# Gated-linear-attention epilogue: gating on the Vector engine, normalised heads written straight into the output operand, and the hi/lo split of the last head moved into the next phase

A Trainium2 kernel in Tile, reviewed for correctness before it was run.

## The reference

~~~python
import jax, jax.numpy as jnp
from jax import lax
import numpy as np
D_MODEL = 2048
BATCH = 1
SEQ = 256
DEPTH = 1
N_META = 16
BLOCK = 128
PAD = BLOCK - N_META
EPS = 1e-6
MASK_VALUE = -1e30
FOX_HEADS = 8
FOX_HEAD_DIM = D_MODEL // 16
FOX_WIDTH = FOX_HEADS * FOX_HEAD_DIM
GLA_HEADS = 4
GLA_KEY_WIDTH = D_MODEL // 2
GLA_VAL_WIDTH = D_MODEL
GLA_DK = GLA_KEY_WIDTH // GLA_HEADS
GLA_DV = GLA_VAL_WIDTH // GLA_HEADS
GLA_RANK = 16
GLA_TAU = 16.0
GLA_CHUNK = 64
D_FF = 4 * D_MODEL
SPLITS = (FOX_WIDTH, FOX_WIDTH, FOX_WIDTH, FOX_HEADS,
          GLA_KEY_WIDTH, GLA_KEY_WIDTH, GLA_VAL_WIDTH, GLA_VAL_WIDTH, GLA_RANK,
          D_MODEL, D_MODEL)
D_IN_PROJ = 3 * FOX_WIDTH + FOX_HEADS + 2 * GLA_KEY_WIDTH + 2 * GLA_VAL_WIDTH + GLA_RANK + 2 * D_MODEL
kernel_name = "fox_gla_gated_hybrid_block"
def rmsnorm(x, g):
    xf = x.astype(jnp.float32)
    y = xf * lax.rsqrt(jnp.mean(xf * xf, axis=-1, keepdims=True) + EPS)
    return (y * g.astype(jnp.float32)).astype(x.dtype)
def split_heads(t, h):
    b, l, _ = t.shape
    return t.reshape(b, l, h, -1).transpose(0, 2, 1, 3)
def forgetting_attention(q, k, v, f_logit, b_forget):
    B, L, _ = q.shape
    Lp = L + PAD
    pad4 = ((0, 0), (0, 0), (PAD, 0), (0, 0))
    qh = jnp.pad(split_heads(q, FOX_HEADS), pad4)
    kh = jnp.pad(split_heads(k, FOX_HEADS), pad4)
    vh = jnp.pad(split_heads(v, FOX_HEADS), pad4)
    log_f = jax.nn.log_sigmoid((f_logit + b_forget).astype(jnp.float32))
    log_f = jnp.pad(log_f.transpose(0, 2, 1), ((0, 0), (0, 0), (PAD, 0)))
    c = jnp.cumsum(log_f, axis=-1)
    scale = FOX_HEAD_DIM ** -0.5
    pos = np.arange(Lp)
    outs = []
    for i in range(Lp // BLOCK):
        q0, q1 = i * BLOCK, (i + 1) * BLOCK
        s = jnp.einsum('bhqd,bhkd->bhqk', qh[:, :, q0:q1], kh[:, :, :q1],
                       preferred_element_type=jnp.float32) * scale
        s = s + c[:, :, q0:q1, None] - c[:, :, None, :q1]
        mask = (pos[None, :q1] <= pos[q0:q1, None]) & (pos[None, :q1] >= PAD)
        s = jnp.where(mask, s, MASK_VALUE)
        p = jax.nn.softmax(s, axis=-1)
        outs.append(jnp.einsum('bhqk,bhkd->bhqd', p.astype(vh.dtype), vh[:, :, :q1]))
    o = jnp.concatenate(outs, axis=2)[:, :, PAD:]
    return o.transpose(0, 2, 1, 3).reshape(B, L, FOX_WIDTH)
def gated_linear_attention(q, k, v, g):
    B, L, _ = q.shape
    Lp = L + PAD
    N, C = Lp // GLA_CHUNK, GLA_CHUNK
    def chunks(t):
        t = jnp.pad(t.astype(jnp.float32), ((0, 0), (PAD, 0), (0, 0)))
        return t.reshape(B, N, C, GLA_HEADS, -1).transpose(0, 3, 1, 2, 4)
    qc = chunks(q) * (GLA_DK ** -0.5)
    kc, vc, gc = chunks(k), chunks(v), chunks(g)
    b = jnp.cumsum(gc, axis=3)
    b_last = b[:, :, :, -1:]
    q_dec = qc * jnp.exp(b)
    k_inv = kc * jnp.exp(-b)
    k_end = kc * jnp.exp(b_last - b)
    causal = np.tril(np.ones((C, C), dtype=bool))
    a = jnp.where(causal, jnp.einsum('bhnck,bhnsk->bhncs', q_dec, k_inv), 0.0)
    o_intra = jnp.einsum('bhncs,bhnsv->bhncv', a, vc)
    def step(S, inp):
        qd, ke, vv, dl = inp
        o = jnp.einsum('bhck,bhkv->bhcv', qd, S)
        S = S * dl[..., None] + jnp.einsum('bhck,bhcv->bhkv', ke, vv)
        return S, o
    S0 = jnp.zeros((B, GLA_HEADS, GLA_DK, GLA_DV), jnp.float32)
    xs = (jnp.moveaxis(q_dec, 2, 0), jnp.moveaxis(k_end, 2, 0), jnp.moveaxis(vc, 2, 0),
          jnp.moveaxis(jnp.exp(b_last[:, :, :, 0]), 2, 0))
    _, o_inter = lax.scan(step, S0, xs)
    o = o_intra + jnp.moveaxis(o_inter, 0, 2)
    return o.transpose(0, 2, 3, 1, 4).reshape(B, Lp, GLA_VAL_WIDTH)[:, PAD:]
def head_rmsnorm(o, g):
    B, L, _ = o.shape
    oh = o.reshape(B, L, GLA_HEADS, GLA_DV)
    oh = oh * lax.rsqrt(jnp.mean(oh * oh, axis=-1, keepdims=True) + EPS)
    return oh.reshape(B, L, GLA_VAL_WIDTH) * g.astype(jnp.float32)
def hybrid_mixer(xn, w_in, b_forget, w_alpha2, b_alpha, gla_norm_g, w_o_fox, w_o_gla, w_out):
    proj = xn @ w_in
    split_points = np.cumsum(SPLITS)[:-1].tolist()
    (fq, fk, fv, ff, gq, gk, gv, gr, ga, gate_fox, gate_gla) = jnp.split(proj, split_points, axis=-1)
    o_fox = forgetting_attention(fq, fk, fv, ff, b_forget)
    g_log = jax.nn.log_sigmoid((ga @ w_alpha2 + b_alpha).astype(jnp.float32)) / GLA_TAU
    o_gla = gated_linear_attention(gq, gk, gv, g_log)
    o_gla = (head_rmsnorm(o_gla, gla_norm_g) * jax.nn.silu(gr.astype(jnp.float32))).astype(xn.dtype)
    y = jax.nn.sigmoid(gate_fox) * (o_fox @ w_o_fox) + jax.nn.sigmoid(gate_gla) * (o_gla @ w_o_gla)
    return y @ w_out
def squared_relu_mlp(xn, w1, w2):
    return jnp.square(jax.nn.relu(xn @ w1)) @ w2
def setup_inputs(seed: int = 0) -> dict:
    key = jax.random.key(seed)
    ks = jax.random.split(key, 16)
    nrm = lambda k, shape, fan_in: jax.random.normal(k, shape, jnp.float32) * (fan_in ** -0.5)
    gain = lambda k, shape: 1.0 + 0.02 * jax.random.normal(k, shape, jnp.float32)
    return {
        "x": jax.random.normal(ks[0], (BATCH, SEQ, D_MODEL), jnp.float32),
        "meta_tokens": jax.random.normal(ks[1], (N_META, D_MODEL), jnp.float32),
        "norm_mix_g": gain(ks[2], (DEPTH, D_MODEL)),
        "w_in": nrm(ks[3], (DEPTH, D_MODEL, D_IN_PROJ), D_MODEL),
        "b_forget": jax.random.uniform(ks[4], (DEPTH, FOX_HEADS), jnp.float32, 1.0, 5.0),
        "w_alpha2": nrm(ks[5], (DEPTH, GLA_RANK, GLA_KEY_WIDTH), GLA_RANK),
        "b_alpha": 0.01 * jax.random.normal(ks[6], (DEPTH, GLA_KEY_WIDTH), jnp.float32),
        "gla_norm_g": gain(ks[7], (DEPTH, GLA_VAL_WIDTH)),
        "w_o_fox": nrm(ks[8], (DEPTH, FOX_WIDTH, D_MODEL), FOX_WIDTH),
        "w_o_gla": nrm(ks[9], (DEPTH, GLA_VAL_WIDTH, D_MODEL), GLA_VAL_WIDTH),
        "w_out": nrm(ks[10], (DEPTH, D_MODEL, D_MODEL), D_MODEL),
        "norm_mlp_g": gain(ks[11], (DEPTH, D_MODEL)),
        "w_ff1": nrm(ks[12], (DEPTH, D_MODEL, D_FF), D_MODEL),
        "w_ff2": nrm(ks[13], (DEPTH, D_FF, D_MODEL), D_FF),
        "final_norm_g": gain(ks[14], (D_MODEL,)),
    }
def reference(x, meta_tokens, norm_mix_g, w_in, b_forget, w_alpha2, b_alpha, gla_norm_g,
              w_o_fox, w_o_gla, w_out, norm_mlp_g, w_ff1, w_ff2, final_norm_g):
    B = x.shape[0]
    meta = jnp.broadcast_to(meta_tokens[None].astype(x.dtype), (B, N_META, D_MODEL))
    h = jnp.concatenate([meta, x], axis=1)
    for l in range(DEPTH):
        h = h + hybrid_mixer(rmsnorm(h, norm_mix_g[l]), w_in[l], b_forget[l], w_alpha2[l],
                             b_alpha[l], gla_norm_g[l], w_o_fox[l], w_o_gla[l], w_out[l])
        h = h + squared_relu_mlp(rmsnorm(h, norm_mlp_g[l]), w_ff1[l], w_ff2[l])
    return rmsnorm(h, final_norm_g)[:, N_META:]
_drawn_inputs = setup_inputs
def setup_inputs(seed=0):
    import zlib
    import numpy as np
    out = dict(_drawn_inputs(seed))
    spreads = {}
    factors = {'norm_mix_g': 3.667,
     'b_alpha': 8.0,
     'gla_norm_g': 8.0,
     'norm_mlp_g': 11.643,
     'final_norm_g': 7.759}
    for name, (base, spread) in spreads.items():
        noise = np.random.default_rng([zlib.crc32(name.encode()), seed]).standard_normal(out[name].shape)
        drawn = base * np.exp(spread * noise) if base else spread * noise
        out[name] = __import__('jax').numpy.asarray(drawn.astype(out[name].dtype))
    for name, factor in factors.items():
        out[name] = (out[name] * factor).astype(out[name].dtype)
    return out
~~~

## The kernel before

This version passed the check below.

Parts that the change does not touch are left out, as marked.

~~~python
from contextlib import ExitStack
import concourse.bass as bass
import concourse.tile as tile
from concourse import mybir
from concourse._compat import with_exitstack
F32 = mybir.dt.float32
F32R = mybir.dt.float32r
BF16 = mybir.dt.bfloat16
I32 = mybir.dt.int32
AF = mybir.ActivationFunctionType
ALU = mybir.AluOpType
AX = mybir.AxisListType
PSUM = bass.MemoryType.PSUM
P = 128
D = 2048
KT = D // P
NM = 16
NT = 256
NA = NM + NT
EPS = 1e-6
FOX_H, FOX_D = 8, 128
GLA_H, GLA_DK, GLA_DV = 4, 256, 512
C = 64
R = (NM + C - 1, NM + 3 * C - 1, 2 * P - 1)
G1, G2 = P - NM, 2 * P - NM
Q = NT + (NT - G1) + NM
STACK = ((0, 0, 0), (16, 0, 0), (64, 1, 0), (96, 0, 1))
D_FF = 8192
NG = 4
MASKED = -1e30
BIG = 3.0e38
RAW = 5
NL = 4
SQ = 32
O_FQ, O_FK, O_FV, O_FF = 0, 1024, 2048, 3072
O_GQ, O_GK, O_GV, O_GR = 3080, 4104, 5128, 7176
O_GA, O_GF, O_GG = 9224, 9240, 11288
def stream():
    s = []
    for h in range(GLA_H):
        gates = [("in", O_GR + 512 * h + 128 * i, 0) for i in range(4)]
        keys = [("in", O_GK + 256 * h + 128 * i, 0) for i in range(2)]
# ... lines 43 to 55 left out
    for g in range(NG):
        s += [("ff1", 2048 * g + 128 * j, 0) for j in range(KT)]
        s += [("ff2", 128 * j, 2048 * g) for j in range(KT)]
    return s
@with_exitstack
def trunk(ctx: ExitStack, tc: tile.TileContext, hT, w_small, w_all, consts, w_alpha2, out):
    nc = tc.nc
    serial = [0]
    def nm(s):
        serial[0] += 1
        return f"{s}_{serial[0]}"
    const = ctx.enter_context(tc.tile_pool(name="const", bufs=1))
    keep = ctx.enter_context(tc.tile_pool(name="keep", bufs=1))
    wp = ctx.enter_context(tc.tile_pool(name="wp", bufs=5))
    tmp = ctx.enter_context(tc.tile_pool(name="tmp", bufs=2))
    dram = ctx.enter_context(tc.tile_pool(name="dram", bufs=1, space=bass.MemoryType.DRAM))
    pg = ctx.enter_context(tc.tile_pool(name="pg", bufs=3, space=PSUM))
    px = ctx.enter_context(tc.tile_pool(name="px", bufs=5, space=PSUM))
    cum = ExitStack()
    lin = cum.enter_context(tc.tile_pool(name="lin", bufs=1))
    def bank(pool, s):
        return pool.tile([P, 512], F32, tag="bank", name=nm(s))
    pin = tc.keep_in_program_order
    waiting = []
    def later(n, fn):
        waiting.append([n, fn])
    def issued():
# ... lines 83 to 91 left out
    HK = KT // 2
    def pair():
        return wp.tile([P, HK, 2, P], F32R, tag="wt", name=nm("wt"))
    def weight_half(c, i, hi=None):
        raw = wp.tile([P, HK * P], F32, tag="raw", name=nm("raw"), bufs=RAW)
        both = pair()
        lo = both[:, :, 1, :]
        if hi is None:
            hi = both[:, :, 0, :]
        def step(k0, n):
            k = slice(k0, k0 + n)
            cols = slice(k0 * P, (k0 + n) * P)
            nc.sync.dma_start(raw[:, cols], w_all[c][:, i * HK * P + cols.start : i * HK * P + cols.stop])
            r = raw.rearrange("p (k m) -> p k m", m=P)[:, k, :]
            nc.scalar.copy(hi[:, k, :], r)
            nc.vector.tensor_tensor(lo[:, k, :], r, hi[:, k, :].bitcast(F32), op=ALU.subtract)
        return hi, lo, step
    def next_weights(keep_hi=None):
        c = chunk[0]
        chunk[0] += 1
        parts = []
        for i in range(2):
            hi, lo, step = weight_half(c, i, None if keep_hi is None else keep_hi[:, HK * i : HK * (i + 1), :])
            step(0, HK)
            parts.append((hi, lo))
        return lambda k: (parts[k // HK][0][:, k % HK, :], parts[k // HK][1][:, k % HK, :])
    def mac2(ps, hi, lo, x, first, last):
        nc.tensor.matmul(ps, hi, x, start=first, stop=False)
        nc.tensor.matmul(ps[:, 0:NT], lo, x[:, 0, :], start=False, stop=last)
    def gemm2(w, x, k0=0, nk=KT):
        ps = bank(pg, "ps")
        for k in range(nk):
            hi, lo = w(k0 + k)
            mac2(ps, hi, lo, x[k], k == 0, k == nk - 1)
        issued()
        return ps
    def gemm_all(w, x, n=NA):
        ps = bank(pg, "psa")
        for k in range(KT):
            hi, lo = w(k)
            nc.tensor.matmul(ps[:, 0:n], hi, x[:, k, 0, :], start=(k == 0), stop=False)
            nc.tensor.matmul(ps[:, 0:n], lo, x[:, k, 0, :], start=False, stop=False)
            nc.tensor.matmul(ps[:, 0:n], hi, x[:, k, 1, :], start=False, stop=(k == KT - 1))
        issued()
        return ps
    evicted = [None]
    def total(ps, t=None):
        b = tmp.tile([P, NT], F32, tag="evb", name=nm("evb"))
        nc.scalar.copy(b, ps[:, NT:512])
        if t is None:
            t = tmp.tile([P, NT], F32, tag="evt", name=nm("evt"), bufs=4)
        evicted[0] = nc.vector.tensor_tensor(t, ps[:, 0:NT], b, op=ALU.add)
        return t
    def split_to(dst_hi, dst_lo, src):
        nc.scalar.copy(dst_hi, src)
        nc.vector.tensor_tensor(dst_lo, src, dst_hi.bitcast(F32), op=ALU.subtract)
    def split(pool, tag, src, bufs=None):
        kw = {} if bufs is None else {"bufs": bufs}
        hi = pool.tile(list(src.shape), F32R, tag=tag + "h", name=nm(tag + "h"), **kw)
        lo = pool.tile(list(src.shape), F32R, tag=tag + "l", name=nm(tag + "l"), **kw)
        split_to(hi, lo, src)
        return hi, lo
    def three(out, lhs, rhs, first, last):
        nc.tensor.matmul(out, lhs[0], rhs[0], start=first, stop=False)
        nc.tensor.matmul(out, lhs[0], rhs[1], start=False, stop=False)
        nc.tensor.matmul(out, lhs[1], rhs[0], start=False, stop=last)
    ones = const.tile([P, NA], F32, name="ones")
    nc.vector.memset(ones, 1.0)
    ones_r = const.tile([P, P], F32R, name="ones_r")
    nc.scalar.copy(ones_r, ones[:, 0:P])
    def root(sums, n, scale, room=None):
        if room is None:
            room = [tmp.tile([P, 3], F32, tag=t, name=nm(t))[:, 0:n] for t in ("rv", "ry", "ri", "rr")]
        v, y, i, r = room
        i = i.bitcast(I32)
        nc.vector.tensor_scalar(v, sums, scale, EPS, op0=ALU.mult, op1=ALU.add)
        nc.vector.tensor_scalar(i, v.bitcast(I32), 1, None, op0=ALU.logical_shift_right)
        nc.vector.tensor_scalar(y.bitcast(I32), i, -1.0, 1597463007.0, op0=ALU.mult, op1=ALU.add)
        for _ in range(3):
            nc.vector.tensor_tensor(r, y, y, op=ALU.mult)
            nc.vector.scalar_tensor_tensor(r, r, -0.5, v, op0=ALU.mult, op1=ALU.mult)
            nc.vector.scalar_tensor_tensor(y, r, 1.5, y, op0=ALU.add, op1=ALU.mult)
        return y
    def token_sums(ps, parts, tiles):
        for c, t in enumerate(tiles):
            for i, p in enumerate(parts):
                nc.tensor.matmul(ps[:, c : c + 1], p[:, t : t + P], ones[:, 0:1], start=(i == 0),
                                 stop=(i == len(parts) - 1))
    def spread(ps, y, tiles, n):
        d = tmp.tile([P, NA], F32, tag="diag", name=nm("diag"), bufs=1)[:, 0:n]
        done = 0
        for c, t in enumerate(tiles):
            nc.vector.tensor_scalar(d[:, done : t + P], ident[:, done - t :], y[:, c : c + 1], None,
                                    op0=ALU.mult)
            done = t + P
        nc.tensor.matmul(ps[:, 0:n], ones[:, 0:P], d, start=True, stop=True)
    def operand(pool, name, size, places, tag):
        t = pool.tile([P, size], F32R, tag=tag, name=nm(name))
        rows = []
        for at, gap in places:
            both = t[:, at : at + 2 * gap].rearrange("p (o t) -> p o t", t=gap) if at + 2 * gap <= size else None
            rows.append(both[:, :, 0:NT])
        return rows
    S1, S2 = 10264, 8244
    AT_S1 = [(40 + 512 * k, NT) for k in range(KT)]
    AT_S2 = [(16 + 512 * k, NT) for k in range(KT)]
    h = keep.tile([P, KT, NA + 3], F32, name="h")
    x = keep.tile([P, S1], F32R, tag="s1", name="x")
    x = x[:, 24 : 24 + 640 * KT].rearrange("p (k o t) -> p k o t", o=2, t=320)[:, :, :, 0:NA]
    xt = [x[:, k, :, NM:NA] for k in range(KT)]
    cons = const.tile([P, 426], F32, name="cons")
    eps = cons[:, 425:426]
    nc.vector.memset(eps, EPS)
    ident, scan = cons[:, 0:P], cons[:, P : P + NA]
    ggn, ba, bf = cons[:, 400:416], cons[:, 416:424], cons[:, 424:425]
    room = keep.tile([P, KT * 2 * NT], F32, tag="s2", name="room")
    at_room = [0]
    def take(*shape):
# ... lines 210 to 214 left out
        if len(shape) == 2:
            ap = ap.rearrange("p (a b) -> p a b", b=shape[1])
        return ap
    wsm = take(KT, 40)
    wa2 = take(1024)
    nc.gpsimd.memset(wa2, 0.0)
    def gain(i, k):
        return h[:, k, NA + i : NA + i + 1]
    NF = 7
    warm = bank(px, "warm")
# ... lines 225 to 232 left out
    def first_weights(c0, n, k0):
        raw = wp.tile([P, HK * P], F32, tag="raw", name=nm("raw"), bufs=RAW)
        both = pair()[:, 0 : 2 * n].rearrange("p (c k) o m -> p c k o m", k=2)
        hi, lo = both[:, :, :, 0, :], both[:, :, :, 1, :]
        r = raw[:, 0 : 2 * n * P].rearrange("p (c k m) -> p c k m", k=2, m=P)
        def load(k, nk):
            rows = w_all[c0 : c0 + n, :, (k0 + k) * P : (k0 + k + nk) * P]
            pin(nc.sync.dma_start(r[:, :, k : k + nk, :], rows.rearrange("c p (k m) -> p c k m", m=P)))
        def cut(k, nk, at):
            ks = slice(k, k + nk)
            at(nc.scalar.copy(hi[:, :, ks, :], r[:, :, ks, :]))
            at(nc.vector.tensor_tensor(lo[:, :, ks, :], r[:, :, ks, :], hi[:, :, ks, :].bitcast(F32),
                                       op=ALU.subtract))
        return hi, lo, load, cut
    def load_h(eng, k0, n):
        pin(eng.dma_start(h[:, k0 : k0 + n, :], hT[:, k0 : k0 + n, :]))
# ... lines 249 to 254 left out
    def load_stage(s):
        stages[s] = [first_weights(c0, n, 2 * s) for c0, n in ((0, 4), (4, 3))]
        for k in range(2) if s < 2 else (0,):
            if s == 1:
                load_h(nc.sync, 2 + k, 1)
            for hi, lo, load, cut in stages[s]:
                load(k, 1 if s < 2 else 2)
            if s == k == 0:
# ... lines 263 to 270 left out
    for s in range(KT // 2):
# ... lines 272 to 275 left out
        for kk in range(2):
            k = 2 * s + kk
            at = pin if s < 2 else lambda ins: ins
            if k == 0:
                at(nc.vector.tensor_scalar(x[:, k, 0, :], h[:, k, 0:NA], gain(0, k), None, op0=ALU.mult))
            else:
                at(nc.scalar.activation(x[:, k, 0, :], h[:, k, 0:NA], AF.Identity, scale=gain(0, k)))
            at(nc.vector.scalar_tensor_tensor(x[:, k, 1, :], h[:, k, 0:NA], gain(0, k),
                                              x[:, k, 0, :].bitcast(F32), op0=ALU.mult, op1=ALU.subtract))
            for hi, lo, load, cut in (wa, wb):
                if s < 2:
                    cut(kk, 1, at)
                elif kk == 0:
                    cut(0, 2, at)
            at = [(w[0][:, c, kk, :], w[1][:, c, kk, :]) for w, n in ((wa, 4), (wb, 3)) for c in range(n)]
            st, sp = k == 0, k == KT - 1
            for c, (hi, lo) in enumerate(at):
                ps = first_ps[c]
                if c < NF - 1:
                    nc.tensor.matmul(ps, hi, x[:, k, :, NM:NA], start=st, stop=False)
                else:
                    nc.tensor.matmul(ps[:, 0:NA], hi, x[:, k, 0, :], start=st, stop=False)
                    nc.tensor.matmul(ps[:, 0:NA], hi, x[:, k, 1, :], start=False, stop=False)
            for c, (hi, lo) in enumerate(at):
                ps = first_ps[c]
                if c < NF - 1:
                    nc.tensor.matmul(ps[:, 0:NT], lo, x[:, k, 0, NM:NA], start=False, stop=sp)
                else:
                    nc.tensor.matmul(ps[:, 0:NA], lo, x[:, k, 0, :], start=False, stop=sp)
        if s % 2:
            square(s // 2)
# ... lines 307 to 326 left out
    rb = keep.tile([P, NA], F32, tag="rb", name="rb")
# ... lines 328 to 337 left out
    stack = lin.tile([P, 1024], F32R, name="stack_w"), lin.tile([P, NA], F32R, name="stack_g")
    decay += [lin.tile([P, 2, Q + NA], F32, name=f"decay{i}") for i in range(2, GLA_H)]
# ... lines 340 to 349 left out
    def decays(hd):
# ... lines 351 to 354 left out
        for i in range(2):
# ... lines 356 to 360 left out
            nc.vector.tensor_scalar(zm[:, i, :], z, b, 0.0, op0=ALU.add, op1=ALU.min)
        nc.scalar.activation(za, za, AF.Exp, scale=-1.0)
        nc.scalar.activation(za, za, AF.Ln, bias=1.0)
        nc.vector.tensor_tensor(zm, zm, za, op=ALU.subtract)
        for i in range(2):
            nc.vector.tensor_tensor_scan(za[:, i, :], ones, zm[:, i, :], 0.0, op0=ALU.mult, op1=ALU.add)
        ref = tmp.tile([P, 2, 3], F32, tag="ref", name=nm("ref"))
        neg = tmp.tile([P, 2, 3], F32, tag="neg", name=nm("neg"))
        nc.vector.tensor_scalar(ref[:, :, 0:2], za[:, :, R[0] : R[1] + 1 : R[1] - R[0]], 1.0 / 16.0, None, op0=ALU.mult)
        nc.vector.tensor_scalar(ref[:, :, 2:3], za[:, :, R[2] : R[2] + 1], 1.0 / 16.0, None, op0=ALU.mult)
        nc.vector.tensor_scalar(neg, ref, -1.0, None, op0=ALU.mult)
        at = 0
        for n, g in ((NT, 0), (NT - G1, 1), (NM, 2)):
            for i in range(2):
                nc.scalar.activation(decay[hd][:, i, at : at + n], za[:, i, NA - n :], AF.Exp, scale=1.0 / 16.0,
                                     bias=neg[:, i, g : g + 1])
            at += n
        for g in range(3):
            t = slice(P * g, min(P * (g + 1), NA))
            for i in range(2):
                nc.scalar.activation(decay[hd][:, i, Q + t.start : Q + t.stop], za[:, i, t], AF.Exp, scale=-1.0 / 16.0,
                                     bias=ref[:, i, g : g + 1])
    fdram = dram.tile([1, FOX_H * NA], F32, name="fdram")
    def forget():
# ... lines 385 to 387 left out
        nc.vector.tensor_scalar(fm, fl, bf[32:40, :], 0.0, op0=ALU.add, op1=ALU.min)
        nc.scalar.activation(fa, fa, AF.Exp, scale=-1.0)
        nc.scalar.activation(fa, fa, AF.Ln, bias=1.0)
        nc.vector.tensor_tensor(fm, fm, fa, op=ALU.subtract)
        nc.vector.tensor_tensor_scan(fc, ones[32:40, :], fm, 0.0, op0=ALU.mult, op1=ALU.subtract)
        nc.gpsimd.dma_start(fdram.rearrange("o (h t) -> (o h) t", t=NA), fc)
    og_box = []
    def og_tile():
        if not og_box:
            og_box.append(operand(keep, "og", S2, AT_S2, "s2"))
        return og_box[0]
    def gla_gates(ts):
        sg = att.tile([P, 4, NT], F32, tag="sg", name=nm("sg"))
        for i in range(4):
            t = ts[i] if ts else total(gemm2(next_weights(), xt))
            nc.vector.tensor_tensor(t, t, rbt, op=ALU.mult)
            nc.scalar.activation(sg[:, i, :], t, AF.Sigmoid)
            nc.vector.tensor_tensor(sg[:, i, :], sg[:, i, :], t, op=ALU.mult)
        return sg
    def padded(pool, name, cols, dtype=F32):
        t = pool.tile([P, cols], dtype, name=name)
        nc.gpsimd.memset(t if dtype == F32 else t.bitcast(F32), 0.0)
        return t
    at0 = lin.tile([P, NT], F32, name="at0")
    at2 = padded(lin, "at2", SQ, F32R)
    at2f = lin.tile([P, SQ], F32, name="at2f")
    v0 = [lin.tile([P, GLA_DV], F32R, name=n) for n in ("v0h", "v0l")]
# ... lines 415 to 421 left out
    def gla_head(hd, sg, ready=None):
        ki = att.tile([P, 2, NA], F32, tag="ki", name=nm("ki"))
        q0 = ready[0] if ready else att.tile([P, 2, NT], F32, tag="qd", name=nm("qd"))
        q1 = att.tile([P, 2, NT - G1], F32, tag="q1", name=nm("q1"))
        q2 = att.tile([P, 2, NM], F32, tag="q2", name=nm("q2"))
        k2 = att.tile([P, 2, 2, NM], F32, tag="k2", name=nm("k2"))
# ... lines 428 to 438 left out
        nc.vector.tensor_tensor(q0, q0, e[:, :, 0:NT], op=ALU.mult)
        st = {}
        at1 = att.tile([P, NT - G1], F32, tag="at1", name=nm("at1"))
        def scores():
# ... lines 443 to 449 left out
            nc.scalar.copy(at1, p1)
            f = at2f[0:SQ]
            nc.vector.tensor_tensor(f.rearrange("p (j q) -> p j q", q=NM), p2.unsqueeze(1).to_broadcast([SQ, 2, NM]),
                                    diag[0:SQ].rearrange("p (j q) -> p j q", q=NM), op=ALU.mult)
            nc.scalar.copy(at2[0:SQ], f)
            nc.vector.tensor_tensor(at2[SQ : 2 * SQ], f, at2[0:SQ].bitcast(F32), op=ALU.subtract)
            nc.scalar.copy(at2[2 * SQ : 3 * SQ], f)
            for ap, n, base in ((at0[:, 0:G1], G1, NM), (at1[:, 0:P], P, 0)):
                nc.gpsimd.affine_select(ap, ap, pattern=[[1, n]], compare_op=ALU.is_ge, fill=0.0, base=base,
                                        channel_multiplier=-1)
        v1 = att.tile([P, GLA_DV], F32, tag="v1", name=nm("v1"))
        vT = att.tile([P, 8, 4, SQ], F32, tag="vT", name=nm("vT"))
        vE = att.tile([P, 4 * NM], F32, tag="vE", name=nm("vE"))
        def move():
            rows = dram.tile([2 * P, 4 * P], F32, tag="rows", name=nm("rows"), bufs=2)
            ends = dram.tile([P, 4 * NM], F32, tag="ends", name=nm("ends"), bufs=2)
            nc.gpsimd.dma_start(rows.rearrange("(g p) e -> p g e", p=P), vT.rearrange("p (g j) c s -> p g (j c s)", j=4))
            nc.gpsimd.dma_start(ends, vE)
            moved = st["moved"] = att.tile([P, 2, 4, 4, SQ], F32, tag="oT", name=nm("moved"))
            src = rows.rearrange("(b d) (j e) -> j d b e", d=SQ, e=P)
            for j in range(4):
                nc.gpsimd.dma_start(moved[SQ * j : SQ * (j + 1)].rearrange("p g i c s -> p (g i) (c s)"), src[j])
            moved = st["last"] = att.tile([P, 2, 4, SQ], F32, tag="last", name=nm("last"))
            src = ends.rearrange("(b d) (j e) -> j d b e", d=SQ, e=SQ)
            for j in range(2):
                for q in range(3):
                    nc.gpsimd.dma_start(moved[SQ * q : SQ * (q + 1), j], src[j])
        def turn():
            turned = att.tile([P, GLA_DV + 2 * P], F32, tag="vT", name=nm("turned"))
            for g, dst in ((0, turned), (1, v1)):
                for c in range(4):
                    nc.vector.transpose(dst[:, P * c : P * (c + 1)], st["moved"][:, g, :, c, :])
            n, low = 3 * SQ, slice(2 * SQ, 3 * SQ)
            end = turned[:, GLA_DV:]
            nc.vector.transpose(end[0:n], st["last"][0:n].rearrange("p j i s -> p (j i s)"))
            nc.scalar.copy(v2[0:n], end[0:n])
            nc.vector.tensor_tensor(v2[low], end[low], v2[low].bitcast(F32), op=ALU.subtract)
            split_to(*v0, turned[:, 0:GLA_DV])
        later(5, scores)
        for i in range(4):
            ps = gemm_all(next_weights(), x)
            nc.vector.tensor_tensor(vT[:, :, i, :], ps[:, 0 : 2 * P].rearrange("p (j s) -> p j s", s=SQ),
                                    rb[:, 0 : 2 * P].rearrange("p (j s) -> p j s", s=SQ), op=ALU.mult)
            nc.vector.tensor_tensor(vE[:, NM * i : NM * (i + 1)], ps[:, 2 * P : NA], rb[:, 2 * P :], op=ALU.mult)
        move()
        def outputs():
            with tc.issue_after(evicted[0].ins):
                turn()
            oT = st["oT"] = att.tile([P, 4, NT], F32, tag="oT", name=nm("oT"))
            a0 = split(att, "a0", at0)
            so = st["so"] = take(4, NT) if hd == 0 else att.tile([P, 4, NT], F32, tag="vT", name=nm("so"))
            po = [bank(px, "po").rearrange("p (j t) -> p j t", t=NT) for _ in range(2)]
            for c in range(4):
                three(po[c // 2][:, c % 2, :], [e[:, P * c : P * (c + 1)] for e in v0], a0, c % 2 == 0, False)
            for i, pj in enumerate(po):
                nc.tensor.matmul(pj[:, :, G2:], v2[:, P * i : P * (i + 1)], at2, start=False, stop=False)
            for i, pj in enumerate(po):
                for j in range(2):
                    v = slice(P * (2 * i + j), P * (2 * i + j + 1))
                    nc.tensor.matmul(pj[:, j, G1:], v1[:, v], at1, start=False, stop=(j == 1))
                nc.scalar.copy(oT[:, 2 * i : 2 * i + 2, :], pj)
                nc.scalar.activation(so[:, 2 * i : 2 * i + 2, :], pj, AF.Square)
            nc.gpsimd.tensor_tensor(so[:, 0:2, :], so[:, 0:2, :], so[:, 2:4, :], op=ALU.add)
            nc.gpsimd.tensor_tensor(so[:, 0, :], so[:, 0, :], so[:, 1, :], op=ALU.add)
            if "sg" in st:
                gated()
            st["sq"] = split(att, "a0", so[:, 0, :])
        def sums():
            pr = bank(px, "pr")[:, 0:NT]
            for i in range(2):
                nc.tensor.matmul(pr, ones_r, st["sq"][i], start=(i == 0), stop=(i == 1))
            st["y"] = root(pr, NT, 1.0 / GLA_DV, [st["so"][:, i, :] for i in (1, 2, 3, 3)])
            if "sg" in st:
                factor()
        def gated():
            nc.gpsimd.tensor_tensor(st["oT"], st["oT"], st["sg"], op=ALU.mult)
        def factor():
            for i in range(4):
                j = 4 * hd + i
                nc.vector.scalar_tensor_tensor(st["oT"][:, i, :], st["oT"][:, i, :], ggn[:, j : j + 1], st["y"],
                                               op0=ALU.mult, op1=ALU.mult)
        def scale():
            for i in range(4):
                j = 4 * hd + i
                split_to(og_tile()[j][:, 0, :], og_tile()[j][:, 1, :], st["oT"][:, i, :])
        later(3, outputs)
        later(4, sums)
        if sg is None:
            st["sg"] = gla_gates(None)
            gated()
            factor()
            scale()
        else:
            st["sg"] = sg
            later(7, scale)
    att = cum.enter_context(tc.tile_pool(name="att", bufs=1, reuse_waits="tile"))
    ts = [total(ps) for ps in first_ps[0:4]]
    qd0 = att.tile([P, 2, NT], F32, tag="qd", name=nm("qd"))
    for tag, n in (("ki", 2 * NA), ("q1", 2 * (NT - G1)), ("q2", 2 * NM), ("k2", 4 * NM), ("at1", NT - G1), ("v1", GLA_DV)):
        att.tile([P, n], F32, tag=tag, name=nm(tag))
    for i in range(2):
        total(first_ps[4 + i], qd0[:, i, :])
    norm1_sums()
    ps = bank(pg, "psa")
    for k in range(KT):
        for o in range(2):
            nc.tensor.matmul(ps[:, 0:NA], small[k // HK][:, k % HK, :], x[:, k, o, :], start=(k == o == 0),
                             stop=(k == KT - 1 and o == 1))
    issued()
    norm1_spread()
    nc.vector.tensor_tensor(ga, ps[:, 0:NA], rb, op=ALU.mult)
    nc.gpsimd.dma_start(fb, ga[48:56])
    sg0 = gla_gates(ts[0:4])
    table = nc.scalar.preload_act_table_set("natural_log_exp_and_others")
    tc.keep_in_program_order(table)
    def with_table(fn, *args):
        with tc.issue_after(table.ins):
            fn(*args)
    for hd in range(GLA_H):
        later(1 + 3 * hd, lambda hd=hd: with_table(decays, hd))
    later(3 * GLA_H - 1, lambda: with_table(forget))
    gla_head(0, sg0, (qd0, first_ps[NF - 1]))
    for hd in range(1, GLA_H):
        gla_head(hd, None)
    flush()
    og = og_tile()
    cum.close()
    late = ctx.enter_context(tc.tile_pool(name="late", bufs=1, reuse_waits="tile"))
    of = late.tile([P, FOX_H, 2, NT], F32R, name="of")
    oft = [of[:, k] for k in range(FOX_H)]
    fox = ExitStack()
    att = fox.enter_context(tc.tile_pool(name="fox", bufs=2, reuse_waits="tile"))
    BL = ((0, NM + P, 0), (1, NA, NM + P))
    vcs = [padded(late, f"vc{i}", P, F32R) for i in range(2)]
    pcs = [padded(late, f"pc{i}", NM, F32R) for i in range(2)]
    own = padded(late, "own", 1)
    for q in range(3):
        nc.gpsimd.memset(own[SQ * q : SQ * (q + 1)], 1.0)
        nc.gpsimd.memset(own[SQ * q : SQ * q + NM], 0.0)
    def forget_sums(hd):
        t = att.tile([P, NA], F32, tag="negc", name=nm("negc"))
        nc.gpsimd.dma_start(t, fdram[:, NA * hd : NA * (hd + 1)].to_broadcast([P, NA]))
        return t
    sums = [forget_sums(0)]
    def fox_head(hd):
        fk = att.tile([P, NA], F32, tag="fk", name=nm("fk"))
        fq = att.tile([P, NT], F32, tag="fq", name=nm("fq"), bufs=1)
        ps = gemm_all(next_weights(), x)
        evicted[0] = nc.vector.tensor_tensor(fk, ps[:, 0:NA], rb, op=ALU.mult)
        t = total(gemm2(next_weights(), xt))
        nc.vector.scalar_tensor_tensor(fq, t, FOX_D ** -0.5, rbt, op0=ALU.mult, op1=ALU.mult)
        fks, fqs = split(att, "fks", fk, 1), split(att, "fqs", fq[:, P:], 1)
        pr_ = att.tile([P, 416], F32, tag="pr", name=nm("pr"))
        st = att.tile([P, 8], F32, tag="st", name=nm("st"))
        nc0 = att.tile([P, NM + P], F32, tag="nc0", name=nm("nc0"))
        negc = sums[hd]
        if hd + 1 < FOX_H:
            sums.append(forget_sums(hd + 1))
        nc.gpsimd.tensor_copy(nc0[:, 0:NM], negc[:, 0:NM])
        for dst, src in ((nc0[:, NM:], negc[:, NM : NM + P]), (negc[:, NM + P :],) * 2):
            nc.gpsimd.affine_select(dst, src, pattern=[[-1, P]], compare_op=ALU.is_ge, fill=MASKED, base=0,
                                    channel_multiplier=1)
        box = {}
        def wide_scores():
            box["pq"] = bank(px, "pq")
            three(box["pq"][:, BL[1][2] :][:, 0:NA], fqs, fks, True, True)
        def scores():
            pq = box["pq"]
            nc.tensor.matmul(pq[:, 0 : BL[0][1]], fq[:, 0:P], fk[:, 0 : BL[0][1]], start=True, stop=True)
            for b, n, at0 in BL:
                pp = pr_[:, at0 : at0 + n]
                nc.vector.tensor_tensor_reduce(pp, pq[:, at0 : at0 + n], nc0 if b == 0 else negc, -1.0, BIG,
                                               op0=ALU.add, op1=ALU.min, accum_out=st[:, b : b + 1])
                nc.scalar.activation(pp, pp, AF.Exp, scale=-1.0, bias=st[:, b : b + 1],
                                     accum_out=st[:, 2 + b : 3 + b])
            nc.vector.reciprocal(st[:, 4:6], st[:, 2:4])
            for b, n, at0 in BL:
                pp = pr_[:, at0 : at0 + n]
                nc.vector.tensor_scalar(pp, pp, st[:, 4 + b : 5 + b], None, op0=ALU.mult)
        vT = att.tile([P, NA], F32, tag="vT", name=nm("vT"))
        vc, pc = vcs[hd % 2], pcs[hd % 2]
        q1 = NM + P
        rows = dram.tile([5 * P, P], F32, tag="fox_rows", name=nm("rows"), bufs=2)
        ends = dram.tile([6 * SQ, SQ], F32, tag="fox_ends", name=nm("ends"), bufs=2)
        grid = rows.rearrange("(g p) e -> p g e", p=P)
        rest = ends.rearrange("(b d) e -> d b e", d=SQ)
        def move_v():
            nc.gpsimd.dma_start(grid[:, 0:2, :], vT[:, 0 : 2 * P].rearrange("p (g e) -> p g e", e=P))
            nc.gpsimd.dma_start(ends[0:P], vT[:, NA - SQ :])
        def move_p():
            nc.gpsimd.dma_start(grid[:, 2, :], pr_[:, 0:P])
            nc.gpsimd.dma_start(grid[:, 3:5, :], pr_[:, q1 : q1 + 2 * P].rearrange("p (g e) -> p g e", e=P))
            last = pr_[P - SQ :, P:].rearrange("p (b e) -> p b e", e=SQ)[:, 0:9:8, :]
            nc.gpsimd.dma_start(rest[:, 4:6, :], last)
            moved = box["moved"] = att.tile([P, 5, 4, SQ], F32, tag="moved", name=nm("moved"), bufs=1)
            src = rows.rearrange("(b d) (j e) -> j d b e", d=SQ, e=SQ)
            for j in range(4):
                nc.gpsimd.dma_start(moved[SQ * j : SQ * (j + 1)].rearrange("p g i s -> p (g i) s"), src[j])
            last = box["last"] = att.tile([P, 6, SQ], F32, tag="last", name=nm("last"), bufs=1)
            for j in range(3):
                nc.gpsimd.dma_start(last[SQ * j : SQ * (j + 1)], rest)
        def turn():
            moved, n = box["moved"], 3 * SQ
            last = box["last"][0:n].rearrange("p b e -> p (b e)")
            pT = box["pT"] = att.tile([P, NM + P], F32, tag="pT", name=nm("pT"))
            vb = box["vb"] = att.tile([P, P], F32, tag="vb", name=nm("vb"), bufs=1)
# ... lines 656 to 665 left out
            p_end = p_end[:, 3 * NM :]
            nc.scalar.activation(pc[0:n], p_end, AF.Identity, scale=own[0:n])
            nc.vector.scalar_tensor_tensor(pc[SQ : 2 * SQ], p_end[SQ : 2 * SQ], own[SQ : 2 * SQ],
                                           pc[SQ : 2 * SQ].bitcast(F32), op0=ALU.mult, op1=ALU.subtract)
# ... lines 670 to 681 left out
        steps.append((wide_scores, scores, wide_out, out_v, turn))
        later(1, lambda: fox_slot(hd))
        ps = gemm_all(next_weights(), x)
        evicted[0] = nc.vector.tensor_tensor(vT, ps[:, 0:NA], rb, op=ALU.mult)
# ... lines 686 to 688 left out
    def fox_slot(n):
# ... lines 690 to 692 left out
        if n:
            later(2 if n < FOX_H - 1 else 1, lambda: fox_turn(n - 1))
    def fox_turn(hd):
        with tc.issue_after(evicted[0].ins):
# ... lines 697 to 699 left out
    def gate():
        t = total(gemm2(next_weights(), xt))
        nc.gpsimd.tensor_tensor(t, t, rbt, op=ALU.mult)
        s = late.tile([P, NT], F32, tag="gate", name=nm("gate"), bufs=6)
        nc.scalar.activation(s, t, AF.Sigmoid)
        return s
    def fox_out(hd):
        steps[hd][2]()
        steps[hd][3]()
    later(2, lambda: fox_out(FOX_H - 2))
    later(3, lambda: fox_turn(FOX_H - 1))
    later(4, lambda: fox_out(FOX_H - 1))
    ahead = [gate() for _ in range(4)]
    flush()
    fox.close()
    mix = ExitStack()
    yf = mix.enter_context(tc.tile_pool(name="mix", bufs=1, reuse_waits="tile")).tile([P, KT, NT], F32, name="yf")
# ... lines 717 to 727 left out
    for j in range(KT):
        split_to(y[j][:, 0, :], y[j][:, 1, :], yf[:, j, :])
    mix.close()
    gat = ctx.enter_context(tc.tile_pool(name="gat", bufs=2, reuse_waits="tile"))
    ht = h[:, :, NM:NA]
    x2 = operand(keep, "x2", S2, AT_S2, "s2")
    def square_sum(j, acc):
        if j == 0:
            nc.scalar.activation(acc, ht[:, j, :], AF.Square)
        else:
            sq = gat.tile([P, NT], F32, tag="hsq", name=nm("hsq"))
# ... lines 739 to 743 left out
    def last_root(s):
        q = tmp.tile([P, 3], F32, tag="rq", name=nm("rq"))[:, 0:1]
        pin(nc.scalar.activation(q, s, AF.Sqrt, scale=1.0 / D, bias=eps))
        v = tmp.tile([P, 3], F32, tag="rv", name=nm("rv"))[:, 0:1]
        pin(nc.vector.tensor_scalar(v, s, -0.5 / D, -0.5 * EPS, op0=ALU.mult, op1=ALU.add))
        y = tmp.tile([P, 3], F32, tag="ry", name=nm("ry"))[:, 0:1]
        pin(nc.vector.reciprocal(y, q))
        r = tmp.tile([P, 3], F32, tag="rr", name=nm("rr"))[:, 0:1]
        pin(nc.vector.scalar_tensor_tensor(r, y, y, v, op0=ALU.mult, op1=ALU.mult))
        pin(nc.vector.scalar_tensor_tensor(y, r, 1.5, y, op0=ALU.add, op1=ALU.mult))
        return y
    acc2 = gat.tile([P, NT], F32, tag="acc", name="acc2", bufs=1)
    for j in range(KT):
        add_residual(j, gemm2(next_weights(), y))
        nc.scalar.activation(x2[j][:, 0, :], ht[:, j, :], AF.Identity, scale=gain(1, j))
        nc.vector.scalar_tensor_tensor(x2[j][:, 1, :], ht[:, j, :], gain(1, j),
                                       x2[j][:, 0, :].bitcast(F32), op0=ALU.mult, op1=ALU.subtract)
        square_sum(j, acc2)
    r2b = keep.tile([P, NT], F32, tag="rb", name="r2b")
# ... lines 763 to 767 left out
    def norm2_spread():
        spread(box["ps"], box["y"], (0, P), NT)
        nc.scalar.copy(r2b, box["ps"][:, 0:NT])
    later(1, norm2_sums)
    later(2, norm2_spread)
    def relu2(a, f, ps):
        t = total(ps)
        nc.vector.scalar_tensor_tensor(t, t, 0.0, r2b, op0=ALU.max, op1=ALU.mult)
        s = gat.tile([P, NT], F32, tag="asq", name=nm("asq"))
        nc.vector.tensor_tensor(s, t, t, op=ALU.mult)
        split_to(a[f][:, 0, :], a[f][:, 1, :], s)
    acc = gat.tile([P, NT], F32, tag="acc", name="acc3", bufs=1)
    for g in range(NG):
# ... lines 781 to 791 left out
        for j in range(KT - NL if last else KT):
            add_residual(j, gemm2(next_weights(), a))
            if last:
                square_sum(j, acc)
                nc.scalar.activation(ht[:, j, :], ht[:, j, :], AF.Identity, scale=gain(2, j))
                if j == 0:
                    tc.keep_in_program_order(nc.scalar.preload_act_table_set("sqrt_and_others"))
    whi = keep.tile([P, NL, KT, P], F32R, tag="s2", name="whi_last")
# ... lines 800 to 807 left out
    def half(t0, before, after):
        tok = slice(t0, t0 + P)
        for n in range(NL):
# ... lines 811 to 819 left out
            sq = gat.tile([P, P], F32, tag="sq", name=nm("sq"))
            pin(nc.scalar.activation(sq, ht[:, j, tok], AF.Square))
            pin(nc.scalar.activation(ht[:, j, tok], ht[:, j, tok], AF.Identity, scale=gain(2, j)))
            if n < NL - 1:
                nc.gpsimd.tensor_tensor(acc[:, tok], acc[:, tok], sq, op=ALU.add)
            after.get(n, none)()
        return sq
    pn = [bank(px, "pn3") for _ in range(2)]
    scaled = late.tile([P, 2, KT, P], F32, tag="of", name="scaled")
    box = {}
    none = lambda: None
    def root_of(i, sq):
        tok = slice(P * i, P * (i + 1))
# ... lines 833 to 835 left out
    def spread_last(i):
# ... lines 837 to 839 left out
        pin(nc.tensor.matmul(pn[i][:, 0:P], box[i].to_broadcast([P, P]), ident, start=True, stop=True))
    def scale(i, j0, n, queue):
        tok = slice(P * i, P * (i + 1))
        o = scaled[:, i, j0 : j0 + n, :]
# ... lines 844 to 846 left out
    def first_half(j0):
        scale(0, j0, 4, nc.sync)
        scale(0, j0 + 4, 4, nc.sync)
    sq = half(0, {}, {})
    sq = half(P, {0: lambda: root_of(0, sq), 1: lambda: spread_last(0)},
# ... lines 852 to 854 left out
    for i, (j0, n) in enumerate(((0, 1), (1, 3), (4, 4), (8, 4), (12, 2), (14, 2))):
        scale(1, j0, n, nc.sync if i % 2 else nc.scalar)
def kernel(**inputs):
    import numpy as np
# ... lines 859 to 862 left out
    def tiled(v):
        return np.ascontiguousarray(v.reshape(-1, P).T)
    def kxm(w):
        k, m = w.shape
        return w.reshape(k // P, P, m).transpose(1, 0, 2)
    w_in = a["w_in"][0]
    mats = {"in": w_in, "out": a["w_out"][0], "fox": a["w_o_fox"][0], "gla": a["w_o_gla"][0],
# ... lines 870 to 900 left out
    args = [nc.dram_tensor(f"{k}_dram", v.shape, mybir.dt.from_np(v.dtype), kind="ExternalInput").ap()
            for k, v in arrays.items()]
    out = nc.dram_tensor("out_dram", (2, P, KT, P), F32, kind="ExternalOutput").ap()
# ... lines 904 to 906 left out
    o = r.results[0]["out_dram"]
    return np.ascontiguousarray(o.transpose(0, 3, 2, 1)).reshape(1, NT, D)
~~~

## The change

The epilogue of each gated-linear-attention head multiplies the output by its gate, applies the norm factor and gain, and splits the result into a rounded high part and a residual for the output projection. The new version gates on the Vector engine and lets `factor` write its fp32 product directly into the low half of the `og` operand. `parts` then rounds that into the high half and subtracts in place. Head 3 hands its `parts` back to the caller, so that the split runs under the first forgetting-attention matmuls rather than in front of the phase change.

~~~diff
--- before.py
+++ after.py
@@ -521,28 +521,30 @@
             st["y"] = root(pr, NT, 1.0 / GLA_DV, [st["so"][:, i, :] for i in (1, 2, 3, 3)])
             if "sg" in st:
                 factor()
         def gated():
-            nc.gpsimd.tensor_tensor(st["oT"], st["oT"], st["sg"], op=ALU.mult)
+            nc.vector.tensor_tensor(st["oT"], st["oT"], st["sg"], op=ALU.mult)
         def factor():
             for i in range(4):
                 j = 4 * hd + i
-                nc.vector.scalar_tensor_tensor(st["oT"][:, i, :], st["oT"][:, i, :], ggn[:, j : j + 1], st["y"],
-                                               op0=ALU.mult, op1=ALU.mult)
-        def scale():
-            for i in range(4):
-                j = 4 * hd + i
-                split_to(og_tile()[j][:, 0, :], og_tile()[j][:, 1, :], st["oT"][:, i, :])
+                nc.vector.scalar_tensor_tensor(og_tile()[j][:, 1, :].bitcast(F32), st["oT"][:, i, :], ggn[:, j : j + 1],
+                                               st["y"], op0=ALU.mult, op1=ALU.mult)
+        def parts():
+            for j in range(4 * hd, 4 * hd + 4):
+                hi, lo = og_tile()[j][:, 0, :], og_tile()[j][:, 1, :]
+                split_to(hi, lo, lo.bitcast(F32))
         later(3, outputs)
         later(4, sums)
         if sg is None:
             st["sg"] = gla_gates(None)
             gated()
             factor()
-            scale()
+            if hd < GLA_H - 1:
+                parts()
         else:
             st["sg"] = sg
-            later(7, scale)
+            later(7, parts)
+        return parts
     att = cum.enter_context(tc.tile_pool(name="att", bufs=1, reuse_waits="tile"))
     ts = [total(ps) for ps in first_ps[0:4]]
     qd0 = att.tile([P, 2, NT], F32, tag="qd", name=nm("qd"))
     for tag, n in (("ki", 2 * NA), ("q1", 2 * (NT - G1)), ("q2", 2 * NM), ("k2", 4 * NM), ("at1", NT - G1), ("v1", GLA_DV)):
@@ -569,10 +571,11 @@
         later(1 + 3 * hd, lambda hd=hd: with_table(decays, hd))
     later(3 * GLA_H - 1, lambda: with_table(forget))
     gla_head(0, sg0, (qd0, first_ps[NF - 1]))
     for hd in range(1, GLA_H):
-        gla_head(hd, None)
+        last_parts = gla_head(hd, None)
     flush()
+    later(2, last_parts)
     og = og_tile()
     cum.close()
     late = ctx.enter_context(tc.tile_pool(name="late", bufs=1, reuse_waits="tile"))
     of = late.tile([P, FOX_H, 2, NT], F32R, name="of")
~~~

## The check

The check is the build for the chip, then a run in the instruction-level simulator with its race detector on. The run must end, and the outputs must be finite and agree with the reference within bounds. The ways it can end:

A. it passes
B. a data race: two accesses to the same memory (SBUF, PSUM or DRAM) that nothing orders, a PSUM bank conflict among them
C. a semaphore race: a wait that different increments can meet, or an increment or clear that is not ordered with a wait and can change what the wait sees
D. deadlock or hang: instructions wait on each other for ever, whether the build finds the cycle, the simulator stops, or the run times out
E. NaN or inf turns up in an output or on the way
F. wrong values: finite, but they differ from the reference by more than the check allows
G. a read of memory that was never written or still holds another tile's data, or an access out of bounds
H. the build refuses the kernel: no space, an operand or instruction that the hardware rules do not allow, or a check of the builder such as low-precision accumulation
I. the chip stops the program with an error

## The review, before the run

**Least trusted place: the slot shared by `room` and `og`.** Both come from `keep`, which has `bufs=1`, under tag `"s2"`: `room = keep.tile([P, KT * 2 * NT], F32, tag="s2", name="room")` and `operand(keep, "og", S2, AT_S2, "s2")`. There is one slot, so the first write to `og` must wait until every accessor of `room` has finished. What matters is which instruction first writes `og`, and whether anything at or after it still touches `room`.

Before the change, the first write was in `scale`, queued with `later(7, scale)` for head 0. It read only `st["oT"]`, a tile of `att`. The multiply that reads `st["y"]` wrote `oT` in place, so it never touched `og`.

After the change, the first write is in `factor`. Tracing head 0:
- `gla_head(0, sg0, ...)` queues `outputs` at 3 and `sums` at 4, then sets `st["sg"] = sg`. No product is issued in between, so `"sg" in st` holds when `sums` runs during head 1, and `sums` calls `factor`.
- In `outputs`, `so = st["so"] = take(4, NT) if hd == 0 else ...`. For head 0 this is a piece of `room`, assuming the partly elided `take` slices `room`, as `at_room` indicates.
- `root(pr, NT, ..., [st["so"][:, i, :] for i in (1, 2, 3, 3)])` unpacks `v, y, i, r` and returns `y`. So `st["y"]` is `so[:, 2, :]`, which lies inside `room`.
- `factor` writes `og_tile()[j][:, 1, :]` and reads `st["y"]` in the same `scalar_tensor_tensor`.

That instruction needs the `s2` slot for `og`. The slot is freed by the release of `room`, and that release depends on all readers of `room`, this instruction included. The next three trips of the loop (`i` = 1 to 3) also read `y`. The instruction therefore waits on itself, and a second buffer does not exist. Heads 1 to 3 take `so` from `att` (tag `vT`) and would be fine, but head 0 comes first.

There is a second exposure. The first `og` write moved from the seventh to the fourth product of head 1. Any other `room` piece still read between those points would add another cycle. The elided lines hide whether one exists, but the `y` cycle needs none.

**Checked and found safe**
- `gated` on Vector: `oT` and `sg` are both SBUF tiles, and Tile orders it against the ScalarE writer of `oT` and against `factor`.
- `parts`: `split_to(hi, lo, lo.bitcast(F32))` copies to `hi` on ScalarE, then subtracts elementwise with output and first input at the same addresses. The dependencies are tracked, and the order is copy, then subtract.
- Rounding, as to the values only: the final write of `lo` is as F32R.
- Layout: each `og` row takes 512 columns from `16 + 512 * k`; the last ends at 8208, within 8244. Halves do not overlap.
- Head 3: `factor` runs before `cum.close()`. `parts` touches only `og`, which is in `keep`, so `later(2, last_parts)` after `flush()` reads no closed pool.
- Heads 1 and 2: `gla_gates(None)` issues four products, so `outputs` and `sums` have run and `st["y"]` exists before the direct `factor()` and `parts()`.
- `last_parts` is bound to head 3's closure, and `parts` uses its own `hd`.
- Numerics: the same product and the same split; only the location of the intermediate changed.
- PSUM: no bank use changes.

The remaining doubt is how the failure is reported. The slot rule makes a deadlock found at build time the natural outcome. A complaint about a read of replaced bytes would need Tile to hand the slot over while `room` still has a reader.

A 3%, B 1%, C 0.5%, D 89%, E 0.5%, F 1%, G 3%, H 2%, I 0%.

Forecast: D

## The result

The version deadlocked.

~~~text
DeadlockException: Deadlock detected!
Tile og_154_1357 (needed by I-1358, InstTensorScalarPtr from kernel.py::529) is waiting for a slot of tag 's2' of pool 'keep' (bufs=1); all of that tag's slots are held by room_86.
Tile moved_187_1670 (needed by I-1671, InstDMACopy from kernel.py::471) is waiting for a slot of tag 'oT' of pool 'att' (bufs=1); all of that tag's slots are held by oT_139_1258.
Tile psa_281_2399 (needed by I-2400, InstMatmult from kernel.py::132) is waiting for a slot of tag 'bank' of pool 'pg' (bufs=3); all of that tag's slots are held by psa_266_2216, psa_271_2277, psa_276_2338.
Tile wt_298_2538 (needed by I-2540, InstTensorCopy from kernel.py::106) is waiting for a slot of tag 'wt' of pool 'wp' (bufs=5); all of that tag's slots are held by wt_278_2390, wt_280_2395, wt_288_2468, wt_290_2473, wt_296_2533.
Tile raw_331_2765 (needed by I-2767, InstDMACopy from kernel.py::104) is waiting for a slot of tag 'raw' of pool 'wp' (bufs=5); all of that tag's slots are held by raw_297_2537, raw_302_2582, raw_304_2587, raw_318_2682, raw_320_2687.
If the tiles on a line above must be live at the same time, raise bufs= for their tag or give some of them another tag.
  line 907, in kernel: with tile.TileContext(nc, schedule_with_timeline_sim=True) as tc:
~~~

## The repair

A later version passed the same check. Against the failing version:

~~~diff
--- before.py
+++ after.py
@@ -65,18 +65,19 @@
         serial[0] += 1
         return f"{s}_{serial[0]}"
     const = ctx.enter_context(tc.tile_pool(name="const", bufs=1))
     keep = ctx.enter_context(tc.tile_pool(name="keep", bufs=1))
     wp = ctx.enter_context(tc.tile_pool(name="wp", bufs=5))
     tmp = ctx.enter_context(tc.tile_pool(name="tmp", bufs=2))
     dram = ctx.enter_context(tc.tile_pool(name="dram", bufs=1, space=bass.MemoryType.DRAM))
     pg = ctx.enter_context(tc.tile_pool(name="pg", bufs=3, space=PSUM))
     px = ctx.enter_context(tc.tile_pool(name="px", bufs=5, space=PSUM))
+    carry = ctx.enter_context(tc.tile_pool(name="carry", bufs=1))
     cum = ExitStack()
     lin = cum.enter_context(tc.tile_pool(name="lin", bufs=1))
     def bank(pool, s):
         return pool.tile([P, 512], F32, tag="bank", name=nm(s))
     pin = tc.keep_in_program_order
     waiting = []
     def later(n, fn):
         waiting.append([n, fn])
     def issued():
@@ -459,19 +460,19 @@
                                         channel_multiplier=-1)
         v1 = att.tile([P, GLA_DV], F32, tag="v1", name=nm("v1"))
         vT = att.tile([P, 8, 4, SQ], F32, tag="vT", name=nm("vT"))
         vE = att.tile([P, 4 * NM], F32, tag="vE", name=nm("vE"))
         def move():
             rows = dram.tile([2 * P, 4 * P], F32, tag="rows", name=nm("rows"), bufs=2)
             ends = dram.tile([P, 4 * NM], F32, tag="ends", name=nm("ends"), bufs=2)
             nc.gpsimd.dma_start(rows.rearrange("(g p) e -> p g e", p=P), vT.rearrange("p (g j) c s -> p g (j c s)", j=4))
             nc.gpsimd.dma_start(ends, vE)
-            moved = st["moved"] = att.tile([P, 2, 4, 4, SQ], F32, tag="oT", name=nm("moved"))
+            moved = st["moved"] = carry.tile([P, 2, 4, 4, SQ], F32, tag="oT", name=nm("moved"))
             src = rows.rearrange("(b d) (j e) -> j d b e", d=SQ, e=P)
             for j in range(4):
                 nc.gpsimd.dma_start(moved[SQ * j : SQ * (j + 1)].rearrange("p g i c s -> p (g i) (c s)"), src[j])
             moved = st["last"] = att.tile([P, 2, 4, SQ], F32, tag="last", name=nm("last"))
             src = ends.rearrange("(b d) (j e) -> j d b e", d=SQ, e=SQ)
             for j in range(2):
                 for q in range(3):
                     nc.gpsimd.dma_start(moved[SQ * q : SQ * (q + 1), j], src[j])
         def turn():
@@ -489,55 +490,55 @@
         for i in range(4):
             ps = gemm_all(next_weights(), x)
             nc.vector.tensor_tensor(vT[:, :, i, :], ps[:, 0 : 2 * P].rearrange("p (j s) -> p j s", s=SQ),
                                     rb[:, 0 : 2 * P].rearrange("p (j s) -> p j s", s=SQ), op=ALU.mult)
             nc.vector.tensor_tensor(vE[:, NM * i : NM * (i + 1)], ps[:, 2 * P : NA], rb[:, 2 * P :], op=ALU.mult)
         move()
         def outputs():
             with tc.issue_after(evicted[0].ins):
                 turn()
-            oT = st["oT"] = att.tile([P, 4, NT], F32, tag="oT", name=nm("oT"))
+            oT = st["oT"] = carry.tile([P, 4, NT], F32, tag="oT", name=nm("oT"))
             a0 = split(att, "a0", at0)
             so = st["so"] = take(4, NT) if hd == 0 else att.tile([P, 4, NT], F32, tag="vT", name=nm("so"))
             po = [bank(px, "po").rearrange("p (j t) -> p j t", t=NT) for _ in range(2)]
             for c in range(4):
                 three(po[c // 2][:, c % 2, :], [e[:, P * c : P * (c + 1)] for e in v0], a0, c % 2 == 0, False)
             for i, pj in enumerate(po):
                 nc.tensor.matmul(pj[:, :, G2:], v2[:, P * i : P * (i + 1)], at2, start=False, stop=False)
             for i, pj in enumerate(po):
                 for j in range(2):
                     v = slice(P * (2 * i + j), P * (2 * i + j + 1))
                     nc.tensor.matmul(pj[:, j, G1:], v1[:, v], at1, start=False, stop=(j == 1))
                 nc.scalar.copy(oT[:, 2 * i : 2 * i + 2, :], pj)
                 nc.scalar.activation(so[:, 2 * i : 2 * i + 2, :], pj, AF.Square)
             nc.gpsimd.tensor_tensor(so[:, 0:2, :], so[:, 0:2, :], so[:, 2:4, :], op=ALU.add)
             nc.gpsimd.tensor_tensor(so[:, 0, :], so[:, 0, :], so[:, 1, :], op=ALU.add)
-            if "sg" in st:
+            if hd == 0:
                 gated()
             st["sq"] = split(att, "a0", so[:, 0, :])
         def sums():
             pr = bank(px, "pr")[:, 0:NT]
             for i in range(2):
                 nc.tensor.matmul(pr, ones_r, st["sq"][i], start=(i == 0), stop=(i == 1))
             st["y"] = root(pr, NT, 1.0 / GLA_DV, [st["so"][:, i, :] for i in (1, 2, 3, 3)])
-            if "sg" in st:
+            if hd == 0:
                 factor()
         def gated():
             nc.vector.tensor_tensor(st["oT"], st["oT"], st["sg"], op=ALU.mult)
         def factor():
             for i in range(4):
                 j = 4 * hd + i
-                nc.vector.scalar_tensor_tensor(og_tile()[j][:, 1, :].bitcast(F32), st["oT"][:, i, :], ggn[:, j : j + 1],
-                                               st["y"], op0=ALU.mult, op1=ALU.mult)
+                nc.vector.scalar_tensor_tensor(st["oT"][:, i, :], st["oT"][:, i, :], ggn[:, j : j + 1], st["y"], op0=ALU.mult,
+                                               op1=ALU.mult)
         def parts():
-            for j in range(4 * hd, 4 * hd + 4):
-                hi, lo = og_tile()[j][:, 0, :], og_tile()[j][:, 1, :]
-                split_to(hi, lo, lo.bitcast(F32))
+            for i in range(4):
+                both = og_tile()[4 * hd + i]
+                split_to(both[:, 0, :], both[:, 1, :], st["oT"][:, i, :])
         later(3, outputs)
         later(4, sums)
         if sg is None:
             st["sg"] = gla_gates(None)
             gated()
             factor()
             if hd < GLA_H - 1:
                 parts()
         else:
@@ -638,29 +639,30 @@
         rest = ends.rearrange("(b d) e -> d b e", d=SQ)
         def move_v():
             nc.gpsimd.dma_start(grid[:, 0:2, :], vT[:, 0 : 2 * P].rearrange("p (g e) -> p g e", e=P))
             nc.gpsimd.dma_start(ends[0:P], vT[:, NA - SQ :])
         def move_p():
             nc.gpsimd.dma_start(grid[:, 2, :], pr_[:, 0:P])
             nc.gpsimd.dma_start(grid[:, 3:5, :], pr_[:, q1 : q1 + 2 * P].rearrange("p (g e) -> p g e", e=P))
             last = pr_[P - SQ :, P:].rearrange("p (b e) -> p b e", e=SQ)[:, 0:9:8, :]
             nc.gpsimd.dma_start(rest[:, 4:6, :], last)
-            moved = box["moved"] = att.tile([P, 5, 4, SQ], F32, tag="moved", name=nm("moved"), bufs=1)
+            both = carry.tile([P, 26 * SQ], F32, tag="oT", name=nm("moved"))
+            moved = box["moved"] = both[:, 0 : 20 * SQ].rearrange("p (g i s) -> p g i s", i=4, s=SQ)
             src = rows.rearrange("(b d) (j e) -> j d b e", d=SQ, e=SQ)
             for j in range(4):
                 nc.gpsimd.dma_start(moved[SQ * j : SQ * (j + 1)].rearrange("p g i s -> p (g i) s"), src[j])
-            last = box["last"] = att.tile([P, 6, SQ], F32, tag="last", name=nm("last"), bufs=1)
+            last = box["last"] = both[:, 20 * SQ :].rearrange("p (b e) -> p b e", e=SQ)
             for j in range(3):
                 nc.gpsimd.dma_start(last[SQ * j : SQ * (j + 1)], rest)
         def turn():
             moved, n = box["moved"], 3 * SQ
             last = box["last"][0:n].rearrange("p b e -> p (b e)")
-            pT = box["pT"] = att.tile([P, NM + P], F32, tag="pT", name=nm("pT"))
+            pT = box["pT"] = att.tile([P, NM + P], F32, tag="pT", name=nm("pT"), bufs=1)
             vb = box["vb"] = att.tile([P, P], F32, tag="vb", name=nm("vb"), bufs=1)
             nc.gpsimd.memset(pT[:, 0:NM], 0.0)
             for dst, g in ((vT[:, 0:P], 0), (vb, 1), (pr_[:, q1 : q1 + P], 2), (pr_[:, q1 + P : q1 + 2 * P], 3),
                            (pT[:, NM:], 4)):
                 nc.vector.transpose(dst, moved[:, g].rearrange("p i s -> p (i s)"))
             v_end, p_end = vT[0:n, P : 2 * P], pr_[0:n, 0 : 2 * SQ]
             nc.vector.transpose(v_end, last[:, 0:P])
             nc.vector.transpose(p_end, last[:, P:])
             nc.vector.tensor_copy(pT[0:NM, 0:NM], p_end[0:NM, NM : 2 * NM])
~~~

## Which parts matter

Each of these was run through the same check:

- only the part of the repair at lines 74 to 74 (from `cum = ExitStack()`) of the failing version: deadlocked, as before
- only the part of the repair at lines 514 to 514 (from `if "sg" in st:`) of the failing version: deadlocked, as before
- only the part of the repair at lines 522 to 534 (from `if "sg" in st:`) of the failing version: passed the check
- only the part of the repair at lines 651 to 657 (from `last = box["last"] = att.tile([P, 6, SQ], F32, tag="last", name=nm("la`) of the failing version: was refused by the build ("IndexError: slice (Some(640), None, None) for dimension 1 is out of range [0, 8] for [128, 8, 2, 128] /   line 908, in kernel: trunk(tc, *args, out) /   line 702, in trunk: fox_head(hd)")

## Why

**The lines.** `room` and `og` share one slot. The code has `room = keep.tile([P, KT * 2 * NT], F32, tag="s2", name="room")` and `operand(keep, "og", S2, AT_S2, "s2")`, and the pool `keep` has `bufs=1`. The first write of `og` therefore has to wait for the release of `room`, which depends on every instruction that touches `room`.

The change moved that first write into `factor`. The instruction there writes `og_tile()[j][:, 1, :].bitcast(F32)` and reads `st["y"]`.

For head 0, `so` comes from `take(4, NT)`. `root` gets `[st["so"][:, i, :] for i in (1, 2, 3, 3)]` and returns its second entry, so `st["y"]` is `so[:, 2, :]`. If `take` hands out pieces of `room`, the instruction reads the old holder of the slot it wants to write. It waits for a release that waits for it, and trips 1 to 3 of its loop read `y` as well.

**The message.** In code order `room` comes first, and `og` is first written at the first trip of head 0's `factor`. The first line agrees: `og_154_1357`, needed at `kernel.py::529`, waits for `s2`, held by `room_86`. Line 529 is the `scalar_tensor_tensor` in `factor`.

The second line follows from the first. Tag `oT` is used in the order head 0 `moved`, head 0 `oT`, head 1 `moved`. Only head 0's `outputs` has run before the first `og` write, so `oT_139_1258` is head 0's. The next tile of the tag, `moved_187_1670`, is head 1's. `factor` reads head 0's `oT`, so that tile cannot be released and head 1's DMA at line 471 waits.

The last three lines, at 132, 106 and 104, come later in code order. They fit a stalled product pipeline: no bank for a matmul, so `wt` is not freed, and then `raw` is not freed. The exact link from `moved_187` to the three held `psa` banks is not worked out here.

**What removes it.** The part at lines 522 to 534 passed on its own. In it `factor` again writes `st["oT"]` in place, and `parts` makes the first `og` write, reading only `st["oT"]`. That write sits at `later(7, parts)` for head 0, as `scale` did in the version that worked. This is a cure for the deadlock: the instruction that takes the slot no longer reads its holder, and the outputs agree with the reference. In that part head 3's `parts`, queued after `flush()`, reads `st["oT"]` of `att` after `cum.close()`; the check passed, and the full repair puts that tile in `carry`, which is opened outside `cum`.

That part also turns `if "sg" in st:` into `if hd == 0:` in `sums`. By reading, this changes nothing. For heads 1 to 3, `st["sg"]` is set only after the four products of `gla_gates(None)`, and `sums` runs within them. No run separates it from the rest of the part.

**What is unrelated to the deadlock.**
- The condition at line 514 alone still deadlocked.
- The `carry` pool at line 74 alone, with no user, still deadlocked.
- The `carry` tiles for `moved` and `oT`, the merged tile in the forgetting-attention phase and `bufs=1` on `pT` are all absent from the part that passed.
- The part at 651 to 657 alone was refused with an `IndexError`. It uses `both` without the line that creates it, so it says nothing about the deadlock.

The Vector engine for `gated` stayed, so it is not the cause either.

**Not settled.** The body of `take` is left out. The passing part removed the read of `y` and also moved the first `og` write from count 4 to count 7. Another reader of `room` between those points could have been a second cycle. A version that writes `og` in `factor` but keeps head 0's `so` outside `room` would separate the two; not run.

## On a chip

The build stops with `DeadlockException` before a program exists, so there is nothing for a chip to run and no harm on a chip is shown. This rests on the tool message and on the code: one slot cannot hold `room` and `og` while one instruction needs both.

## The review in hindsight

The review was right in cause, instruction and letter. The deciding step was to follow `st["y"]` back through `root`'s argument list to `so[:, 2, :]`, then to `take(4, NT)` for head 0, and to set that against the single `s2` slot: "The instruction therefore waits on itself, and a second buffer does not exist." The tool's first line names that pair, `og` waiting and `room_86` holding, at the line in `factor`.

It also saw that the old code wrote `og` from `st["oT"]` only, which is the state the passing part of the repair restores. It marked its dependence on the elided body of `take`, and named the shift from count 7 to count 4 as a possible second cycle. The runs do not separate the two.

It did not follow the stall onward to head 1's `moved` on tag `oT`. That is an effect and did not bear on the forecast. One aside is too strong: another piece of `room` read between the two points "would add another cycle" only if that read waits, directly or through other work, on the `og` write, since ready work may be reordered. No flaw in the main argument shows.

## What to carry to other kernels

When an intermediate is removed by writing a result straight into its final buffer, find which instruction now makes that buffer's first write, and which tile holds the slot until then. Trace every operand of that instruction back to its tile, through helper returns and scratch allocators. If any operand lies in the holder and the tag has one slot, the kernel deadlocks at build. Check the first trip separately where it takes its scratch from a different place than the later trips.
